# A change to a kernel

A Trainium2 kernel in raw Bass. Each change is traced through the code before it is run; then its result is given, and at the end why.

## The inputs

From the reference program:

~~~python
D_MODEL = 1024
BATCH = 1
SEQ = 512
DEPTH = 2
N_EVEN = (DEPTH + 1) // 2
N_ODD = DEPTH // 2
ALPHA = (2 * DEPTH) ** 0.25
BETA = (8 * DEPTH) ** -0.25
LN_EPS = 1e-5
SC_WIDTH = D_MODEL
SC_KERNEL = 3
SSM_INNER = D_MODEL
SSM_HEADDIM = 64
SSM_HEADS = SSM_INNER // SSM_HEADDIM
SSM_GROUPS = 2
SSM_STATE = 128
SSM_CONV = 4
SSM_CHUNK = 128
SSM_XBC = SSM_INNER + 2 * SSM_GROUPS * SSM_STATE
MIX0_IN = 3 * SC_WIDTH + SSM_INNER + SSM_XBC + SSM_HEADS
MIX0_OUT = SC_WIDTH + SSM_INNER
FOX_HEADS = 16
FOX_HEADDIM = D_MODEL // FOX_HEADS
FOX_WIDTH = FOX_HEADS * FOX_HEADDIM
FOX_IN = 3 * FOX_WIDTH + FOX_HEADS
FOX_BLOCK = 128
D_FF = 2816
FFN_KERNEL = 3
DEPTH_2 = 1
HEAD_DIM = 64
DIFF_HEADS = 8
DIFF_VDIM = 2 * HEAD_DIM
NSA_HEADS = 16
NSA_GROUPS = 4
NSA_HPG = NSA_HEADS // NSA_GROUPS
CMP_BLOCK = 32
CMP_STRIDE = 16
CMP_HIDDEN = 256
SEL_BLOCK = 64
SEL_TOP = 16
WINDOW = 512
FORCED_SCORE = 1e4
D_FF_2 = 4 * D_MODEL
ROPE_THETA = 10000.0
EPS = 1e-6
Q_BLOCK = 128
def setup_inputs(seed=0):
    out = dict(first_inputs(seed))
    for name, value in second_inputs(seed + 1).items():
        if name != "x":
            out[name + "_2"] = value
    return out
def setup_inputs(seed=0):
    import zlib
    import numpy as np
    out = dict(_drawn_inputs(seed))
    spreads = {}
    factors = {'ssm_conv_b': 5.913,
     'ssm_d': 2.97,
     'ssm_norm_g': 8.0,
     'ffn_conv_b': 8.0,
     'ln_mix_g_2': 3.545,
     'diff_q_norm_g_2': 6.493,
     'diff_k_norm_g_2': 6.451,
     'diff_lambda_q1_2': 7.604,
     'diff_lambda_k1_2': 6.443,
     'diff_lambda_q2_2': 3.028,
     'diff_subln_g_2': 7.355,
     'nsa_q_norm_g_2': 8.0,
     'nsa_k_norm_g_2': 8.0,
     'cmp_pos_k_2': 8.0,
     'cmp_pos_v_2': 3.751,
     'ln_mlp_g_2': 3.297}
    for name, (base, spread) in spreads.items():
        noise = np.random.default_rng([zlib.crc32(name.encode()), seed]).standard_normal(out[name].shape)
        drawn = base * np.exp(spread * noise) if base else spread * noise
        out[name] = __import__('jax').numpy.asarray(drawn.astype(out[name].dtype))
    for name, factor in factors.items():
        out[name] = (out[name] * factor).astype(out[name].dtype)
    return out
~~~

## The kernel

This version passes the check below. Parts that the changes do not touch are left out, as marked.

~~~python
import math
from collections import namedtuple
from contextlib import ExitStack
import numpy as np
import concourse.bass as bass
from concourse import mybir
F32, F32R, BF16 = mybir.dt.float32, mybir.dt.float32r, mybir.dt.bfloat16
ALU = mybir.AluOpType
ACT = mybir.ActivationFunctionType
AX = mybir.AxisListType.X
P = 128
SEQ, DM = 512, 1024
NC_ = SEQ // P
KT = DM // P
# ... lines 15 to 17 left out
HEADS, HD = 16, 64
# ... lines 19 to 21 left out
FT = DFF // P
# ... lines 23 to 26 left out
NSA_G = 4
HPG = HEADS // NSA_G
MASKED = -1e30
LAMBDA_INIT = 0.8 - 0.6 * math.exp(0.0)
ds = bass.ds
def build(nc, A, out):
# ... lines 33 to 43 left out
    def sems(prefix, names):
        return namedtuple(prefix, names)(*[sem(f"{prefix}_{n}") for n in names.split()])
# ... lines 46 to 57 left out
    X = place("X", [P, KT, SEQ])
    XH = place("XH", [P, KT, SEQ], F32R)
    XL = place("XL", [P, KT, SEQ], F32R)
    IDF = place("IDF", [P, P])
    ONES = place("ONES", [P, P])
    IDB = place("IDB", [P, P], BF16)
    MROW = place("MROW", [P, P], BF16)
    MCOL = place("MCOL", [P, P], BF16)
    PCOL = place("PCOL", [P, 608])
# ... lines 67 to 70 left out
    TINY = place("TINY", [P, 512])
    EPS = place("EPS", [P, 2])
    NM = place("NM", [P, 16])
    RS = place("RS", [P, 16])
    RW = place("RW", [P, 16])
# ... lines 76 to 79 left out
    GT = place("GT", [P, NC_, 48])
# ... lines 81 to 84 left out
    def a_(name, kb, shape, dt=F32):
        size = int(np.prod(shape[1:])) * (2 if dt == BF16 else 4)
        assert arena + kb * 1024 + size <= nc.sbuf_usable_end, (name, (nc.sbuf_usable_end - arena) / 1024)
        return place(name, shape, dt, at=arena + int(kb * 1024))
    PS = ctx.enter_context(nc.psum_tensor("PS", [P, 8, 512], F32))
    C_SC, C_SSM, C_SSMB, C_NG, C_MG2, C_ML2, C_SUB = 0, 24, 72, 84, 92, 100, 108
    C_LMG, C_LMB, C_LFG, C_LFB = 128, 144, 160, 176
    C_FW, C_FB = 256, 520
# ... lines 93 to 102 left out
    def lo(dve, b, U, i, u):
# ... lines 104 to 106 left out
    def mm3(pe, o, wh, wl, ah, al, first, last, rhs_is_weight=False):
# ... lines 108 to 125 left out
    def unit_tm(pe, b, U, i, u, banks, k0, before=None, tile_ready=None):
# ... lines 127 to 139 left out
    def flat(ap):
        return ap.rearrange("p a b -> p (a b)")
# ... lines 142 to 188 left out
    for name, U, bodies, _ in STREAM:
# ... lines 190 to 198 left out
    def loop(e, name, body, peel=0, peel_last=False):
        U, n = size[name]
        cut = n - 1 if (name == final or peel_last) else n
        for i in range(peel):
            body(i)
        if cut > peel:
            with e.Fori(peel, cut) as i:
                body(i)
        if cut < n and cut >= peel:
            body(n - 1)
    stage_end = sem("stage_end")
    passed = {}
    def barrier(e, key, wait=True):
# ... lines 212 to 394 left out
    def xbc_act(act):
        act.drain().then_inc(xb.copied, 4)
        act.drain().then_inc(xb.free, 4)
        def body(i):
            for u in range(5):
                if u < 4:
                    hi(act, first["xbc"], 4, i, u)
                    act.wait_ge(xb.conv, 4 * i + u + 1)
                    act.activation(XP[:, u, 3:3 + SEQ], PS[:, u, :], ACT.Copy).then_inc(xb.copied, 1)
# ... lines 404 to 450 left out
    def ln_act(act, s, g, b, split=True):
        square_act(act, s)
        act.wait_ge(s.ssq, s.at.ssq + KT)
        act.activation(LT[:, 3, :], PS[:, 1, :], ACT.Sqrt, bias=EPS[:, 0:1], scale=1.0 / DM).then_inc(s.std, 1)
# ... lines 455 to 460 left out
    def ln_dve(dve, s, g, b, split=True):
# ... lines 462 to 467 left out
        for m in range(KT):
            dve.tensor_tensor(X[:, m, :], X[:, m, :], LT[:, 2, :], ALU.subtract).then_inc(s.cent, 1)
# ... lines 470 to 476 left out
        for m in range(KT):
# ... lines 478 to 483 left out
            dve.tensor_tensor(XL[:, m, :], X[:, m, :], XH[:, m, :], ALU.subtract).then_inc(s.xl, 1)
    def rms_act(act, s, g):
        square_act(act, s)
        act.wait_ge(s.ssq, s.at.ssq + KT)
        act.activation(LT[:, 3, :], PS[:, 1, :], ACT.Sqrt, bias=EPS[:, 1:2], scale=1.0 / DM).then_inc(s.std, 1)
# ... lines 489 to 492 left out
    def rms_dve(dve, s, g, residual):
# ... lines 494 to 504 left out
        for m in range(KT):
# ... lines 506 to 509 left out
            dve.scalar_tensor_tensor(out=XL[:, m, :], in0=LT[:, (5, 6, 0, 1)[m % 4], :], scalar=PCOL[:, g + m:g + m + 1],
                                     in1=XH[:, m, :], op0=ALU.mult, op1=ALU.subtract).then_inc(s.xl, 1)
# ... lines 512 to 529 left out
        loop(pe, name, body, peel=1, peel_last=True)
# ... lines 531 to 550 left out
        loop(pe, name, body, peel=1)
    def ffn_up_act(act, l, s):
# ... lines 553 to 556 left out
        def body(i):
            for u in range(4):
                ring_step(hi, act, name, i, u)
                act.wait_ge(s.conv, s.at.conv + 4 * i + u + 1)
                act.activation(UP[:, u, 2:2 + SEQ], PS[:, u, :], ACT.Copy).then_inc(s.copied, 1)
                if u % 2:
# ... lines 563 to 566 left out
                    act.activation(FH[:, ds(2 * i + jj, 1), :], FY[:, jj:jj + 1, :], ACT.Copy).then_inc(s.hi, 1)
        loop(act, name, body)
    def ffn_up_dve(dve, l, s):
# ... lines 570 to 572 left out
        def body(i):
            for u in range(4):
# ... lines 575 to 577 left out
                col = C_FW + l * 132 + (u % 2) * FT + j
                dve.wait_ge(s.copied, s.at.copied + 4 * i + u + 5)
                tap = [PCOL[:, ds(col + 44 * t, 1)] for t in range(3)]
                bias = PCOL[:, ds(C_FB + l * 44 + (u % 2) * FT + j, 1)]
# ... lines 582 to 623 left out
    nr = [turn(nar, fm=1, copied=1) for _ in range(3)]
# ... lines 625 to 637 left out
    sd = sems("sd", "tr ev dt e w ln dta t1 scan t2 tot acs exps cb xdec st h yo ydone")
    V_, E_, W_, R_, Q_, LN_, DTA, DTV = t64
    DEC = a_("DEC", 63, [P, 4, 64])
    def ssd_pe(pe):
        narrow_pe(pe, nr[0], 4, SW[0], 0, 16, ACST).then_inc(sd.dt, 1)
# ... lines 643 to 647 left out
        for j in range(10):
# ... lines 649 to 653 left out
            last.then_inc(sd.tr, 1)
# ... lines 655 to 681 left out
    def ssd_act(act):
# ... lines 683 to 685 left out
        act.activation(E_, E_, ACT.Exp, scale=-1.0)
# ... lines 687 to 693 left out
        last.then_inc(sd.exps, 1)
    def ssd_dve(dve):
# ... lines 696 to 718 left out
        for j in range(10):
            dve.wait_ge(sd.tr, j + 1)
# ... lines 721 to 737 left out
        dve.wait_ge(sd.exps, 1)
# ... lines 739 to 769 left out
    sh = sems("sh", "sel bc e m y yd")
    def ssdh_pe(pe):
        with pe.Fori(0, GROUPS) as g:
            for i in range(4):
                n = 8 * g + 2 * i
                for hh in range(2):
                    pe.wait_ge(sh.sel, n + hh + 1)
                    pe.wait_ge(sh.e, n + hh + 1)
# ... lines 778 to 785 left out
                for hh in range(2):
                    pe.wait_ge(sh.m, n + hh + 1)
                    pe.wait_ge(sh.yd, n + hh + 1)
# ... lines 789 to 792 left out
    def ssdh_act(act):
        act.drain().then_inc(sh.e, 2)
        act.drain().then_inc(zs.left, 4)
        with act.Fori(0, GROUPS) as g:
            for i in range(4):
                n = 8 * g + 2 * i
                for hh in range(2):
                    act.wait_ge(sh.bc, n + hh + 1)
                    act.wait_ge(sh.yd, n + hh + 1)
                    for c in range(NC_):
                        last = act.activation(EM[:, hh, c * P:(c + 1) * P], PS[:, hh, c * P:(c + 1) * P], ACT.Exp,
                                              bias=DEC[:, 3, ds(c * 16 + n + hh, 1)])
# ... lines 805 to 809 left out
    def ssdh_dve(dve):
        dve.drain().then_inc(sh.yd, 2)
        with dve.Fori(0, GROUPS) as g:
            for i in range(4):
                n = 8 * g + 2 * i
                for hh in range(2):
                    dve.tensor_copy(SELB[:, hh, :],
                                    IDF[0:16, ds(n + hh, 1)].to_broadcast([HEADS, P])).then_inc(sh.sel, 1)
                for hh in range(2):
                    dve.wait_ge(sh.e, n + hh + 3)
# ... lines 820 to 822 left out
                for hh in range(2):
                    dve.wait_ge(sh.y, n + hh + 1)
# ... lines 825 to 838 left out
    def tm_copies(act, name, s, dst, q):
        act.wait_ge(unit_done, first[name] + 4 * q + 4)
        for c in range(NC_):
            act.activation(dst[:, c, 512 * q:512 * q + 512], PS[:, 4 * (q % 2) + c, :], ACT.Copy).then_inc(s.left, 1)
# ... lines 843 to 851 left out
    gn = sems("gn", "u ss std n tr hi lo")
    def gnorm_pe(pe):
        for f in range(KT):
            pe.wait_ge(gn.n, f // 4 + 1)
            if f >= 4:
                pe.wait_ge(gn.lo, f - 3)
            for c in range(NC_):
                last = pe.transpose(PS[:, f % 4, c * P:(c + 1) * P], YB[:, c, f * P:(f + 1) * P], IDF[:, :])
            last.then_inc(gn.tr, 1)
    def gnorm_act(act):
        for g in range(GROUPS):
            for c in range(NC_):
                act.wait_ge(gn.u, g * NC_ + c + 1)
                act.activation(XS[:, c, g * 512:(g + 1) * 512], YB[:, c, g * 512:(g + 1) * 512], ACT.Square,
                               accum_out=TINY[:, g * NC_ + c:g * NC_ + c + 1])
        act.drain()
        act.activation(TINY[:, 8:16], TINY[:, 0:8], ACT.Sqrt, bias=EPS[:, 0:1], scale=1.0 / 512).then_inc(gn.std, 1)
        for f in range(KT):
            act.wait_ge(gn.tr, f + 1)
            act.activation(YH[:, 8 + f, :], PS[:, f % 4, :], ACT.Copy,
                           scale=PCOL[:, C_NG + f:C_NG + f + 1]).then_inc(gn.hi, 1)
    def gnorm_dve(dve):
# ... lines 874 to 885 left out
        for f in range(KT):
            dve.wait_ge(gn.hi, f + 1)
            dve.scalar_tensor_tensor(out=YL[:, 8 + f, :], in0=PS[:, f % 4, :], scalar=PCOL[:, C_NG + f:C_NG + f + 1],
                                     in1=YH[:, 8 + f, :], op0=ALU.mult, op1=ALU.subtract).then_inc(gn.lo, 1)
    def foxqk_pe(pe):
        name, s = "foxqk", fq
        def body(i):
# ... lines 893 to 896 left out
            if at_start(i, 0):
                narrow_pe(pe, nr[1], 4, SW[0], 16, 32, NCUM).then_inc(fg.f, 1)
        loop(pe, name, body, peel=1)
    attn_s = shared("attn", "qz sc mx ex cb tr pt pv ov")
    NP = 4
    LAG = 3
    def attn_turn(loops, n, slots):
        m = loops * n
        return turn(attn_s, qz=loops, sc=m, mx=m, ex=m + slots, tr=m, pt=m, pv=m + 2, ov=m // NC_ + 2)
    def scores_pe(pe, bank, q, k, qb):
        n = (qb + 1) * P
        pe.matmul(PS[:, bank, 0:n], q, k(n), start=True, stop=False)
        return pe.matmul(PS[:, bank, qb * P:n], IDB[:, :], MROW[:, :], start=False, stop=True)
    def attn_pe(pe, s, loops, n, slots, scores, pblock, PTx, value, ready, width):
        pe.drain().then_inc(s.pv, 2)
        with pe.Fori(0, loops) as i:
            B = i * n
            pe.wait_ge(s.qz, s.at.qz + i + 1)
            for t in range(n + LAG + 1):
                if t < n:
                    if slots <= LAG:
                        pe.wait_ge(s.ex, s.at.ex + B + t + 1)
                    scores(i, t).then_inc(s.sc, 1)
                if LAG <= t < n + LAG:
                    k = t - LAG
                    pe.wait_ge(ready[0], ready[1] + B + k)
                    for b in range(k % 4 + 1):
                        last = pe.transpose(PS[:, 4 + k % 2, b * P:(b + 1) * P], pblock(k, b), IDF[:, :])
                    last.then_inc(s.tr, 1)
                if t > LAG:
                    k = t - LAG - 1
                    pe.wait_ge(s.pt, s.at.pt + B + k + 1)
                    if k % NC_ == 0:
                        pe.wait_ge(s.ov, s.at.ov + (n // NC_) * i + k // NC_ + 1)
                    o = slice((k % NC_) * width, (k % NC_ + 1) * width)
                    for b in range(k % 4 + 1):
                        last = pe.matmul(PS[:, 6 + k // NC_ % 2, o], PTx[:, k % 2, b * P:(b + 1) * P], value(i, k, b),
                                         start=b == 0, stop=b == k % 4)
                    last.then_inc(s.pv, 1)
    def attn_act(act, s, loops, n, slots, queries, exps, PTx):
        act.drain().then_inc(s.ex, slots)
        with act.Fori(0, loops) as i:
            B = i * n
            queries(i).then_inc(s.qz, 1)
            for t in range(n + LAG):
                if t >= LAG:
                    k = t - LAG
                    act.wait_ge(s.tr, s.at.tr + B + k + 1)
                    act.wait_ge(s.pv, s.at.pv + B + k + 1)
                    w = (k % 4 + 1) * P
                    act.activation(PTx[:, k % 2, 0:w], PS[:, 4 + k % 2, 0:w], ACT.Copy).then_inc(s.pt, 1)
                if t < n:
                    act.wait_ge(s.mx, s.at.mx + B + t + 1)
                    exps(t).then_inc(s.ex, 1)
    def attn_dve(dve, s, loops, n, maxima, output, combine=None):
        dve.drain().then_inc(s.ov, 2)
        with dve.Fori(0, loops) as i:
            B = i * n
            for t in range(n + LAG + 2):
                if t < n:
                    dve.wait_ge(s.sc, s.at.sc + B + t + 1)
                    maxima(t).then_inc(s.mx, 1)
                if combine is not None and 1 <= t <= n:
                    combine(B, t - 1).then_inc(s.cb, 1)
                k = t - LAG - 2
                if k >= 0 and k % NC_ == NC_ - 1:
                    dve.wait_ge(s.pv, s.at.pv + B + k + 3)
                    output(i, k // NC_).then_inc(s.ov, 1)
    def one_softmax(act, dve, PBx):
        def exps(t):
            w = (t % 4 + 1) * P
            return act.activation(PBx(t, 0, w), PS[:, t % 4, 0:w], ACT.Exp, bias=NM[:, t % 4:t % 4 + 1],
                                  accum_out=RS[:, t % 16:t % 16 + 1])
        def maxima(t):
# ... lines 971 to 976 stand in the diff
    QT = a_("QT", 64, [P, KT, SEQ])
    QZ = a_("QZ", 80, [P, 4, SEQ])
    PB = a_("PB", 88, [P, NP, SEQ])
    PT = a_("PT", 96, [P, 2, SEQ])
    NCUM = a_("NCUM", 100, [HEADS, SEQ])
    ONE16 = a_("ONE16", 102, [HEADS, SEQ])
    fq = turn(left_s, left=2 + 16)
    fv = turn(left_s, left=8)
    fg = sems("fg", "f w ln sp t1 cum row")
    fa = attn_turn(4, 16, 4)
# ... lines 987 to 1002 left out
    def foxqk_stage_act(act):
# ... lines 1004 to 1007 left out
        act.activation(E_, E_, ACT.Exp, scale=-1.0).then_inc(fg.ln, 1)
# ... lines 1009 to 1052 left out
    def head_queries(act, QZx, src, i):
        for h in range(4):
            last = act.activation(QZx[0:HD, h:h + 1, :], src[(h % 2) * HD:(h % 2 + 1) * HD, ds(2 * i + h // 2, 1), :],
                                  ACT.Copy)
        return last
    def fox_act(act):
        exps, _ = one_softmax(act, None, lambda t, a, b: PB[:, t % NP, a:b])
        attn_act(act, fa, 4, 16, 4, lambda i: head_queries(act, QZ, QT, i), exps, PT)
    def fox_dve(dve):
        def output(i, h):
            rw = RW[:, 4 * (h % 2):4 * (h % 2) + 4]
            dve.reciprocal(rw, RS[:, 4 * (h % 4):4 * (h % 4) + 4])
            dve.drain()
            return dve.tensor_tensor(OB[:, :, ds(i * 256 + h * HD, HD)],
                                     PS[:, 6 + h % 2, 0:256].rearrange("p (c d) -> p c d", c=NC_),
                                     rw.unsqueeze(2).to_broadcast([P, NC_, HD]), ALU.mult)
        _, maxima = one_softmax(None, dve, None)
        attn_dve(dve, fa, 4, 16, maxima, output)
    split_s = shared("split", "tr hi lo")
    def split_fm(src, dh, dl, gain=None, const=1.0):
        s = turn(split_s, tr=KT, hi=KT, lo=KT)
        def f_pe(pe):
            for f in range(KT):
                if f >= 4:
                    pe.wait_ge(s.lo, s.at.lo + f - 3)
                for c in range(NC_):
                    last = pe.transpose(PS[:, f % 4, c * P:(c + 1) * P], src[:, c, f * P:(f + 1) * P], IDF[:, :])
                last.then_inc(s.tr, 1)
        def f_act(act):
            for f in range(KT):
                act.wait_ge(s.tr, s.at.tr + f + 1)
                act.activation(dh[:, f, :], PS[:, f % 4, :], ACT.Copy,
                               scale=const if gain is None else gain).then_inc(s.hi, 1)
        def f_dve(dve):
            for f in range(KT):
                dve.wait_ge(s.hi, s.at.hi + f + 1)
                dve.scalar_tensor_tensor(out=dl[:, f, :], in0=PS[:, f % 4, :],
                                         scalar=const if gain is None else gain,
                                         in1=dh[:, f, :], op0=ALU.mult, op1=ALU.subtract).then_inc(s.lo, 1)
        return f_pe, f_act, f_dve, None
# ... lines 1093 to 1115 left out
    def head_ss_chunk(dve, t, ss, TMP):
        _, nh, w = t.shape
# ... lines 1118 to 1122 left out
    def heads_of(T, c0=0, c1=DM):
# ... lines 1124 to 1128 left out
    def rope_stage(items, TABC, TMP, tabs_at, load=False):
        s = turn(rope_s, tab=len(items), ss=1, rt=1)
        at = [0]
# ... lines 1132 to 1143 left out
        def f_dve(dve):
# ... lines 1145 to 1152 left out
            for k, (T, nh, RAB, _) in enumerate(items):
                for c in range(NC_):
                    rope_chunk(dve, T(c), T(c), nh, RAB, c, TINY[:, at[k] + c * nh:at[k] + (c + 1) * nh], TMP)
        return None, f_act, f_dve, f_pool
    fm_s = shared("fm", "tr ev")
    def to_fm(items, act_too=None, dve_too=None, pool_too=None):
        s = turn(fm_s, tr=len(items), ev=len(items))
        def f_pe(pe):
            for k, (src, _, _) in enumerate(items):
                if k >= 4:
                    pe.wait_ge(s.ev, s.at.ev + k - 3)
                for c in range(NC_):
                    last = pe.transpose(PS[:, k % 4, c * P:(c + 1) * P], src(c), IDF[:, :])
                last.then_inc(s.tr, 1)
        def f_act(act):
            for k, (_, dst, scale) in enumerate(items):
# ... lines 1169 to 1175 stand in the diff
            if act_too is not None:
                act_too(act)
        return f_pe, f_act, dve_too, pool_too
    def per(ap, n):
        return ap.rearrange("p (h d) -> p h d", h=n)
    TQ = a_("TQ", 0, [P, NC_, DM])
    TK = a_("TK", 16, [P, NC_, DM])
    DV = a_("DV", 32, [P, NC_, DM])
    DQF = a_("DQF", 48, [P, KT, SEQ])
    DKF = a_("DKF", 64, [P, KT, SEQ])
    OD = a_("OD", 16, [P, NC_, DM])
# ... lines 1187 to 1189 left out
    TMPD = a_("TMPD", 86, [P, DM])
# ... lines 1191 to 1196 left out
    dl = sems("dl", "a b")
# ... lines 1198 to 1210 left out
    def lam_act(act):
        act.wait_ge(dl.a, 1)
        act.activation(LAM[:, 3:5], LAM[:, 1:3], ACT.Exp).then_inc(dl.b, 1)
# ... lines 1214 to 1230 left out
    def diff_act(act):
        def exps(t):
            w = (t % 4 + 1) * P
            for hh in range(2):
                r, q = 2 * (t % 2) + hh, 2 * (t % NP) + hh
                last = act.activation(PBD[:, q, 0:w], PS[:, r, 0:w], ACT.Exp, bias=NM[:, r:r + 1],
                                      accum_out=RS[:, q:q + 1])
            return last
        attn_act(act, da, 4, 8, 2, lambda i: diff_queries(act, i), exps, PTD)
    def diff_dve(dve):
        def maxima(t):
# ... lines 1242 to 1245 left out
        def combine(B, t):
            w, q = (t % 4 + 1) * P, 2 * (t % NP)
            dve.wait_ge(da.ex, da.at.ex + B + t + 3)
# ... lines 1249 to 1255 left out
        def output(i, h):
            return dve.tensor_copy(OD[:, :, ds(i * 256 + h * P, P)],
                                   PS[:, 6 + h % 2, :].rearrange("p (c d) -> p c d", c=NC_))
        attn_dve(dve, da, 4, 8, maxima, output, combine)
    sl = sems("sl", "ss rt")
    TMPS = a_("TMPS", 32, [P, DM])
    def subln_act(act, step):
        if step == NC_:
            act.wait_ge(sl.ss, 1)
            act.activation(TINY[:, 64:96], TINY[:, 0:32], ACT.Sqrt, bias=EPS[:, 1:2], scale=1.0 / P).then_inc(sl.rt, 1)
    def subln_dve(dve, step):
# ... lines 1267 to 1272 left out
            return
        if step == NC_:
            dve.wait_ge(sl.rt, 1)
            dve.reciprocal(TINY[:, 0:32], TINY[:, 64:96])
            dve.drain()
            dve.tensor_scalar(TINY[:, 0:32], TINY[:, 0:32], 1.0 - LAMBDA_INIT, None, ALU.mult)
            dve.drain()
        c = step - NC_
        dve.tensor_tensor(head(c), head(c), TINY[:, c * 8:(c + 1) * 8].unsqueeze(2).to_broadcast([P, 8, P]),
# ... lines 1282 to 1292 stand in the diff
    RH = a_("RH", 80, [P, 16, P])
    HV = a_("HV", 40, [P, 2, NSA_G, 4, 32])
    VBD = a_("VBD", 84, [P, NSA_G, 4 * HD])
    CKT = a_("CKT", 72, [P, 4, 2, HD])
    cm = sems("cm", "w tr kc2 rh hid gel out ss rt kn kt pos")
    def cmp_dma(act):
        for n, (w1, w2_, pos) in enumerate((("cmp_k_w1_2", "cmp_k_w2_2", "cmp_pos_k_2"),
                                            ("cmp_v_w1_2", "cmp_v_w2_2", "cmp_pos_v_2"))):
            act.dma_start(CW[n][:, :, :], A[w1][0].rearrange("(k p) c -> p k c", p=P)).then_inc(cm.w, 16)
# ... lines 1302 to 1305 left out
    def cmp_pe(pe):
        pe.wait_ge(cm.w, 16 * 7)
        pe.transpose(PS[:, 5, 0:32], CPROW[:, :], IDF[0:32, 0:32]).then_inc(cm.pos, 1)
        for n in range(2):
# ... lines 1310 to 1313 left out
            last.then_inc(cm.tr, 1)
# ... lines 1315 to 1328 left out
        pe.transpose(PS[:, 6, 0:P], CKT[:, 3, :, :].rearrange("p a d -> p (a d)"), IDF[:, :]).then_inc(cm.kt, 1)
# ... lines 1330 to 1335 left out
    def cmp_act(act):
        for n in range(2):
            act.wait_ge(cm.tr, n + 1)
# ... lines 1339 to 1348 left out
        act.activation(LAM[:, 5:6], LAM[:, 6:7], ACT.Sqrt, bias=EPS[:, 1:2], scale=1.0 / HD).then_inc(cm.rt, 1)
# ... lines 1350 to 1356 left out
    def cmp_dve(dve):
# ... lines 1358 to 1375 left out
        dve.tensor_reduce(LAM[:, 6:7], CKT[:, 0, 1, :], AX, ALU.add).then_inc(cm.ss, 1)
# ... lines 1377 to 1389 left out
            dve.tensor_tensor(CKT[:, 3, a, :], CKT[:, 1, 0, :], CKT[:, 1, 1, :], ALU.add)
        dve.drain().then_inc(cm.kn, 1)
        dve.wait_ge(cm.hid, 2)
        dve.memset(VBD[:, :, :], 0.0)
        dve.drain()
        dve.wait_ge(cm.out, 2)
        for a in range(4):
            rows_ = slice(32 * a, 32 * a + 32)
            dve.tensor_copy(VBD[rows_, :, a * HD:(a + 1) * HD], per(PS[rows_, 7, 0:256], NSA_G))
# ... lines 1399 to 1407 stand in the diff
        for g in range(NSA_G):
            for r in range(2):
                half = slice(r * HD, (r + 1) * HD)
                for k in range(2 * NC_):
                    qb, j = divmod(k, 2)
# ... lines 1413 to 1435 stand in the diff
        act.drain().then_inc(ca.sig, 1)
        for g in range(NSA_G):
            act.wait_ge(ca.m, g + 1)
# ... lines 1439 to 1448 stand in the diff
        pool.affine_select(out=CMASK[:, :, :], in_=CMASK[:, :, :], compare_op=ALU.is_ge, fill=MASKED,
                           base=-(CMP_BLOCK - 1), pattern=[[P, NC_], [-CMP_STRIDE, 32]], channel_multiplier=1)
        pool.drain().then_inc(ca.mask, 1)
    def cattn_dve(dve):
        n = NC_ * HPG
        narrow_dve(dve, nr[2], 6, 48, GFM)
        dve.wait_ge(ca.mask, 2)
        dve.wait_ge(ca.sig, 1)
        def over(ap, k):
            return ap.unsqueeze(2).to_broadcast([P, k, 32])
        for g in range(NSA_G):
            sc, mx = SC[g], TINY[:, n * g:n * (g + 1)]
            dve.wait_ge(ca.sc, g + 1)
            for r in range(2):
                dve.tensor_tensor(sc.rearrange("p (a b two) k -> p a b two k", a=NC_, two=2)[:, :, :, r, :],
# ... lines 1464 to 1470 left out
            dve.tensor_tensor(sc, sc, over(mx, n), ALU.subtract)
            dve.drain().then_inc(ca.m, 1)
        dve.wait_ge(ca.ex, NSA_G)
        total, inv, scale = (TINY[:, k * NCH:(k + 1) * NCH] for k in (1, 2, 3))
        for g in range(NSA_G):
            dve.tensor_reduce(total[:, n * g:n * (g + 1)], SC[g], AX, ALU.add)
        dve.drain()
        dve.tensor_scalar(total, total, 1e-30, None, ALU.max)
        dve.drain()
        dve.reciprocal(inv, total)
        dve.drain()
        for g in range(NSA_G):
            dve.tensor_tensor(scale[:, n * g:n * (g + 1)].rearrange("p (a b) -> p a b", a=NC_),
                              inv[:, n * g:n * (g + 1)].rearrange("p (a b) -> p a b", a=NC_),
                              GT[:, :, 12 * g:12 * g + 10:3], ALU.mult)
        dve.drain()
# ... lines 1487 to 1537 stand in the diff
    def merge_pe(pe):
        def body(i):
            for u in range(8):
                jj = u // 4
# ... lines 1542 to 1549 stand in the diff
                jj = u // 4
                ring_step(hi, act, "merge", i, u)
                if u % 4 >= 2:
                    act.wait_ge(mg.free, 2 * i + jj + 1)
                    act.wait_ge(unit_done, first["merge"] + 8 * i + u + 1)
                    act.activation(SG[:, 2 * jj + u % 4 - 2, :], PS[:, u, :], ACT.Sigmoid).then_inc(mg.sig, 1)
                if u % 4 == 3:
                    act.wait_ge(mg.y, 2 * i + jj + 1)
                    act.activation(MXH[:, ds(2 * i + jj, 1), :], MT[:, 2 * jj:2 * jj + 1, :],
                                   ACT.Copy).then_inc(mg.hi, 1)
        loop(act, "merge", body)
    def merge_dve(dve):
        dve.drain().then_inc(mg.free, 2)
        def body(i):
            for u in range(8):
# ... lines 1565 to 1568 left out
                dve.wait_ge(mg.sig, 2 * (2 * i + jj) + 2)
                dve.wait_ge(unit_done, first["merge"] + 8 * i + u + 1)
# ... lines 1571 to 1584 left out
    def mlp_up(name, s, add=None, after=None):
# ... lines 1586 to 1595 left out
        def f_act(act):
            act.drain().then_inc(s.relu, 2)
            def body(i):
                for u in range(2):
# ... lines 1600 to 1604 left out
                    act.activation(MH[:, ds(2 * i + u, 1), :], RL[:, 2 + u:3 + u, :], ACT.Copy).then_inc(s.hi, 1)
# ... lines 1606 to 1621 left out
    def add_banks(dve, done):
        for m in range(KT):
            dve.tensor_tensor(X[:, m, :], X[:, m, :], PS[:, m, :], ALU.add).then_inc(done, 1)
# ... lines 1625 to 1627 left out
    fin = sems("fin", "half add tr out st")
    OT = a_("OT", 0, [P, NC_, DM])
    r0, r1 = (turn(norm_s, cent=KT, sq=KT, ssq=KT, std=1, tmp=KT, hi=KT, xl=KT) for n in range(2))
    def tm_stage(name, s, dst, loads=None, rope=None, after=None, behind=None, beside=None):
# ... lines 1632 to 1644 left out
        T, nh, RAB, gain, TABC, tabs_at, TMP = rope
# ... lines 1646 to 1650 left out
        def f_act(act):
            if loads is not None:
                loads(act)
            for p in range(U * bodies):
# ... lines 1655 to 1657 left out
                if p % 2 == 0 and c < NC_:
                    act.wait_ge(r.ss, r.at.ss + c + 1)
                    act.activation(TINY[:, 256 + c * nh:256 + (c + 1) * nh], TINY[:, c * nh:(c + 1) * nh], ACT.Sqrt,
                                   bias=EPS[:, 1:2], scale=1.0 / HD).then_inc(r.rt, 1)
# ... lines 1662 to 1681 left out
    def finish_pe(pe):
        for f in range(KT):
# ... lines 1684 to 1688 left out
            last.then_inc(fin.tr, 1)
    def finish_dve(dve):
        add_banks(dve, fin.add)
        for f in range(KT):
            dve.wait_ge(fin.tr, f + 1)
            dve.tensor_copy(OT[:, :, f * P:(f + 1) * P],
                            PS[:, f % 4, :].rearrange("p (c t) -> p c t", c=NC_)).then_inc(fin.out, 1)
    def stages(e, kind):
        fns = STAGES[kind]
        for k, fn in enumerate(fns):
            if fn is not None:
                fn(e)
            barrier(e, kind, wait=not (kind == "pe" and plan[k][-1] == AHEAD))
    AHEAD = "ahead"
    plan = [
# ... lines 1704 to 1733 left out
        (lambda e: ssq_pe(e, r0), lambda e: rms_act(e, r0, C_MG2), lambda e: rms_dve(e, r0, C_MG2, False), None, AHEAD),
        tm_stage("dq", dq, TQ, after=r0, loads=lambda act: load_table(act, TABD)) + (AHEAD,),
        tm_stage("dk", dk, TK, rope=(heads_of(TQ), 16, RABQ, "dq", TABD, 16, TMPD), behind="tm") + (AHEAD,),
        tm_stage("dv", dvs, DV, rope=(heads_of(TK), 16, RABK, "dk", TABD, 16, TMPD), behind="tm"),
        to_fm([(lambda c, f=f: TQ[:, c, f * P:(f + 1) * P], DQF[:, f, :], SCALE) for f in range(KT)]
              + [(lambda c, f=f: TK[:, c, f * P:(f + 1) * P], DKF[:, f, :], 1.0) for f in range(KT)],
              lam_act, lam_dve, zero_halves),
        (diff_pe, diff_act, diff_dve, None),
        tm_stage("nq", nq, TQ, loads=lambda act: (load_table(act, TABN), cmp_dma(act)),
                 beside=(subln_act, subln_dve)),
        split_fm(OD, YDH, YDL, gain=PCOL[:, C_SUB:C_SUB + 1]),
        tm_stage("nkv", nkv, T3, rope=(heads_of(TQ), 16, RABN, "nq", TABN, 32, TMPN)),
        (cmp_pe, cmp_act, cmp_dve, None),
        rope_stage([(heads_of(T3, 512, 768), 4, RABKS, "ks"), (heads_of(T3, 1024, 1280), 4, RABKW, "kw")],
# ... lines 1748 to 1758 stand in the diff
        (lambda e: ssq_pe(e, r1), lambda e: rms_act(e, r1, C_ML2), lambda e: rms_dve(e, r1, C_ML2, True), None, AHEAD),
        mlp_up("mupa", ua, after=r1) + (AHEAD,),
        (lambda e: kmajor_pe(e, "mdna", MH, ML, (ua.relu, ua.at.relu + 2 + 16)), lambda e: split_only(hi, e, "mdna"),
         lambda e: split_only(lo, e, "mdna"), None),
        mlp_up("mupb", ub, add=fin.half) + (AHEAD,),
        (lambda e: kmajor_pe(e, "mdnb", MH, ML, (ub.relu, ub.at.relu + 2 + 16)), lambda e: split_only(hi, e, "mdnb"),
         lambda e: split_only(lo, e, "mdnb"), None),
    ]
    plan.append((finish_pe, None, finish_dve, None))
    STAGES = {k: [p[j] for p in plan] for j, k in enumerate(("pe", "act", "dve", "pool"))}
    block = ctx.enter_context(nc.Block())
    @block.sync
    def _(sp):
# ... lines 1772 to 1791 left out
    def _(pool):
        stages(pool, "pool")
    @block.scalar
    def _(act):
# ... lines 1796 to 1798 left out
    def _(dve):
        stages(dve, "dve")
    @block.tensor
    def _(pe):
        stages(pe, "pe")
    ctx.close()
def constants():
    half = HD // 2
    inv = np.float32(10000.0) ** (-np.arange(half, dtype=np.float32) / np.float32(half))
# ... lines 1808 to 1820 left out
    for name, value in {**inputs, **constants()}.items():
# ... lines 1822 to 1828 left out
~~~

## The check

Each version is built for the chip and then run in the instruction-level simulator with its race detector on. The run must end, and the outputs must be finite and agree with the reference within bounds. A version can fail by a data race, a semaphore race, a deadlock, NaN or inf, wrong values, a read of memory that it has not written, or a refusal by the build. The simulator fills memory that was never written with NaN and refuses most reads of bytes that still belong to an earlier tile.

## Change 1, to the kernel above

~~~diff
--- before.py
+++ after.py
@@ -971,6 +971,167 @@
             w = (t % 4 + 1) * P
             return dve.tensor_reduce(NM[:, t % 4:t % 4 + 1], PS[:, t % 4, 0:w], AX, ALU.max, negate=True)
         return exps, maxima
+    SUBS = (((3, 0),), ((2, 0), (0, 384)), ((1, 0),))
+    POFF = (0, 128, 384, 768)
+    NMCOL = {3: 0, 0: 2, 2: 4, 1: 6}
+    CHUNKS = (((0, 0, 0),), ((0, 1, 0), (0, 3, 384)), ((1, 0, 0),), ((1, 1, 0), (1, 3, 384)),
+              ((0, 2, 0), (1, 2, 256)))
+    PTAT = {0: (0, 0), 1: (1, 0), 3: (1, 384)}
+    def pt_of(PTx, hh, b):
+        n = SEQ - b * P
+        if b == 2:
+            return PTx[:, 4, 256 * hh:256 * hh + n]
+        chunk, at = PTAT[b]
+        return PTx[:, 2 * hh + chunk, at:at + n]
+    def pair_sems(prefix):
+        return sems(prefix, "qk sc mx ex rw nr tr pa pd pv oa od")
+    def pair_scores_pe(pe, s, t, sub, query, key, bias=None):
+        i = 3 * t + sub
+        if i >= 2:
+            pe.wait_ge(s.ex, i - 1)
+        banks = [2 * (i % 2) + hh for hh in range(2)]
+        for hh in range(2):
+            for k, (qb, c0) in enumerate(SUBS[sub]):
+                d = c0 + qb * P
+                pe.matmul(PS[:, banks[hh], d:d + P], IDB[:, :], MROW[:, :], start=k == 0, stop=False,
+                          skip_group_check=True)
+        for qb, c0 in SUBS[sub]:
+            n = (qb + 1) * P
+            if bias is not None:
+                for hh in range(2):
+                    pe.matmul(PS[:, banks[hh], c0:c0 + n], *bias(t, hh, n), start=False, stop=False,
+                              skip_group_check=True)
+            for hh in range(2):
+                last = pe.matmul(PS[:, banks[hh], c0:c0 + n], query(t, hh, qb), key(t, hh, n), start=False,
+                                 stop=True, skip_group_check=True)
+        last.then_inc(s.sc, 1)
+    def pair_turn_pe(pe, s, t, chunk, Px):
+        j = 5 * t + chunk
+        if chunk == 0:
+            pe.wait_ge(s.nr, 3 * t + 3)
+        if j >= 2:
+            before = chunk - 2 if chunk >= 2 else chunk + 3
+            done = t if chunk >= 2 else t - 1
+            if before in (0, 2):
+                pe.wait_ge(s.pa, 2 * done + before // 2 + 1)
+            else:
+                pe.wait_ge(s.pd, 3 * done + {1: 1, 3: 2, 4: 3}[before])
+        for hh, b, at in CHUNKS[chunk]:
+            for qb in range(b, NC_):
+                c = at + (qb - b) * P
+                last = pe.transpose(PS[:, 4 + j % 2, c:c + P], Px[:, t % 2, hh, POFF[qb] + b * P:POFF[qb] + (b + 1) * P],
+                                    IDF[:, :])
+        last.then_inc(s.tr, 1)
+    def pair_values_pe(pe, s, t, o, opens, PTx, value):
+        pe.wait_ge(s.pa, 2 * t + 2)
+        pe.wait_ge(s.pd, 3 * t + 3)
+        for b in range(NC_):
+            for hh in range(2):
+                last = pe.matmul(PS[64 * hh:64 * hh + 64, 6 + o % 2, b * P:SEQ], value(t, hh, b), pt_of(PTx, hh, b),
+                                 start=opens and b == 0, stop=b == NC_ - 1, skip_group_check=True)
+        last.then_inc(s.pv, 1)
+    def pair_pe(pe, s, n, Px, PTx, query, key, value, bias=None, first_values=None, per_out=1):
+        for t in range(n + 2):
+            if t < n:
+                pe.wait_ge(s.qk, t // per_out + 1)
+                pair_scores_pe(pe, s, t, 0, query, key, bias)
+            if t >= 2:
+                k = t - 2
+                o = k // per_out
+                if k % per_out == 0 and o >= 2:
+                    pe.wait_ge(s.od, o - 1)
+                if k % per_out == 0 and first_values is not None:
+                    first_values(pe, o)
+                pair_values_pe(pe, s, k, o, k % per_out == 0 and first_values is None, PTx, value)
+            if t < n:
+                pair_scores_pe(pe, s, t, 1, query, key, bias)
+            if 1 <= t <= n:
+                for chunk in range(3):
+                    pair_turn_pe(pe, s, t - 1, chunk, Px)
+            if t < n:
+                pair_scores_pe(pe, s, t, 2, query, key, bias)
+            if 1 <= t <= n:
+                for chunk in range(3, 5):
+                    pair_turn_pe(pe, s, t - 1, chunk, Px)
+    def pair_exps_act(act, s, t, sub, Px):
+        i = 3 * t + sub
+        act.wait_ge(s.mx, i + 1)
+        if sub == 0 and t >= 2:
+            act.wait_ge(s.tr, 5 * (t - 2) + 5)
+        for qb, c0 in SUBS[sub]:
+            n = (qb + 1) * P
+            for hh in range(2):
+                col = 8 * (t % 2) + NMCOL[qb] + hh
+                last = act.activation(Px[:, t % 2, hh, POFF[qb]:POFF[qb] + n], PS[:, 2 * (i % 2) + hh, c0:c0 + n],
+                                      ACT.Exp, bias=NM[:, col:col + 1], accum_out=RS[:, col:col + 1])
+        last.then_inc(s.ex, 1)
+    def pair_copy(e, s, t, chunk, PTx):
+        e.wait_ge(s.tr, 5 * t + chunk + 1)
+        if t:
+            e.wait_ge(s.pv, t)
+        return PTx[:, chunk, :], PS[:, 4 + (5 * t + chunk) % 2, :]
+    def pair_act(act, s, n, Px, PTx, output, per_out=1):
+        for t in range(n + 2):
+            if t < n:
+                pair_exps_act(act, s, t, 0, Px)
+                pair_exps_act(act, s, t, 1, Px)
+            if t >= 2 and (t - 2) % per_out == per_out - 1:
+                act.wait_ge(s.pv, t - 1)
+                output((t - 2) // per_out).then_inc(s.oa, 1)
+            if 1 <= t <= n:
+                for chunk in (0, 2):
+                    act.activation(*pair_copy(act, s, t - 1, chunk, PTx), ACT.Copy).then_inc(s.pa, 1)
+            if t < n:
+                pair_exps_act(act, s, t, 2, Px)
+    def pair_maxima_dve(dve, s, t, sub):
+        i = 3 * t + sub
+        dve.wait_ge(s.sc, i + 1)
+        for qb, c0 in SUBS[sub]:
+            n = (qb + 1) * P
+            for hh in range(2):
+                col = 8 * (t % 2) + NMCOL[qb] + hh
+                last = dve.tensor_reduce(NM[:, col:col + 1], PS[:, 2 * (i % 2) + hh, c0:c0 + n], AX, ALU.max, negate=True)
+        last.then_inc(s.mx, 1)
+    def pair_weights_dve(dve, s, t, sub):
+        i = 3 * t + sub
+        dve.wait_ge(s.ex, i + 1)
+        if t >= 2:
+            dve.wait_ge(s.nr, i - 5)
+        c0, w = ((0, 2), (2, 4), (6, 2))[sub]
+        c0 += 8 * (t % 2)
+        dve.reciprocal(RW[:, c0:c0 + w], RS[:, c0:c0 + w]).then_inc(s.rw, 1)
+    def pair_dve(dve, s, n, PTx, output, per_out=1):
+        for t in range(n + 2):
+            if t < n:
+                pair_maxima_dve(dve, s, t, 0)
+            if 1 <= t <= n:
+                pair_weights_dve(dve, s, t - 1, 2)
+            if t < n:
+                pair_maxima_dve(dve, s, t, 1)
+                pair_weights_dve(dve, s, t, 0)
+            if t >= 2 and (t - 2) % per_out == per_out - 1:
+                o = (t - 2) // per_out
+                dve.wait_ge(s.oa, o + 1)
+                output(o).then_inc(s.od, 1)
+            if 1 <= t <= n:
+                dve.tensor_copy(*pair_copy(dve, s, t - 1, 1, PTx)).then_inc(s.pd, 1)
+            if t < n:
+                pair_maxima_dve(dve, s, t, 2)
+                pair_weights_dve(dve, s, t, 1)
+            if 1 <= t <= n:
+                for chunk in (3, 4):
+                    dve.tensor_copy(*pair_copy(dve, s, t - 1, chunk, PTx)).then_inc(s.pd, 1)
+    def pair_pool(pool, s, n, Px, gate=None):
+        for t in range(n):
+            for sub in range(3):
+                pool.wait_ge(s.rw, 3 * t + sub + 1)
+                for qb, _ in SUBS[sub]:
+                    for hh in range(2):
+                        col = 8 * (t % 2) + NMCOL[qb] + hh
+                        p = Px[:, t % 2, hh, POFF[qb]:POFF[qb] + (qb + 1) * P]
+                        pool.tensor_scalar(p, p, RW[:, col:col + 1], 1.0 if gate is None else gate(t, hh, qb),
+                                           ALU.mult, ALU.mult)
+                pool.drain().then_inc(s.nr, 1)
     KZ = a_("KZ", 0, [P, HEADS, SEQ])
     VT = a_("VT", 32, [P, NC_, DM])
     OB = a_("OB", 48, [P, NC_, DM])
@@ -1169,7 +1330,8 @@
                 act.wait_ge(s.tr, s.at.tr + k + 1)
                 if isinstance(dst, tuple):
                     for h, d in enumerate(dst):
-                        last = act.activation(d[0:HD, :], PS[h * HD:(h + 1) * HD, k % 4, :], ACT.Copy)
+                        for to in range(2):
+                            last = act.activation(d[to * HD:(to + 1) * HD, :], PS[h * HD:(h + 1) * HD, k % 4, :], ACT.Copy)
                     last.then_inc(s.ev, 1)
                 else:
                     act.activation(dst, PS[:, k % 4, :], ACT.Copy, scale=scale).then_inc(s.ev, 1)
@@ -1282,11 +1444,11 @@
                           ALU.mult)
     T3 = a_("T3", 16, [P, NC_, 6 * NSA_G * HD])
     QF = a_("QF", 40, [P, KT, SEQ])
-    KF = [a_("KSF", 56, [P, NSA_G, SEQ]), a_("KWF", 64, [P, NSA_G, SEQ])]
+    KD = [a_("KSD", 56, [P, NSA_G, SEQ]), a_("KWD", 64, [P, NSA_G, SEQ])]
+    VN = [a_("VSN", 80, [P, NC_, NSA_G * HD]), a_("VWN", 0, [P, NC_, NSA_G * HD])]
     TABN, RABN, TMPN = a_("TABN", 72, [P, NC_, 2, HD]), a_("RABN", 74, [P, NC_, 2, HD]), a_("TMPN", 76, [P, DM])
     TABKN, TMPK = a_("TABKN", 64, [P, NC_, 2, HD]), a_("TMPK", 60, [P, DM])
     RABKS, RABKW = a_("RABKS", 56, [P, NC_, 2, HD]), a_("RABKW", 58, [P, NC_, 2, HD])
-    ON = a_("ON", 0, [P, NC_, DM])
     nq, nkv = turn(left_s, left=8), turn(left_s, left=12)
     CW = [a_("CWK", 40, [P, 16, CMP_HIDDEN]), a_("CWV", 56, [P, 16, CMP_HIDDEN])]
     KC2 = a_("KC2", 72, [P, NSA_G, SEQ])
@@ -1399,9 +1561,9 @@
     NCH = NSA_G * NC_ * HPG
     SC = [T3[:, g, 0:512].rearrange("p (n k) -> p n k", k=32) for g in range(NSA_G)]
     CMASK = T3[:, 0, 512:512 + P].rearrange("p (c n) -> p c n", c=NC_)
-    PTC = a_("PTC", 72, [P, 2, SEQ])
+    PTC = a_("PTC", 72, [P, NSA_G, SEQ])
     GFM = PTC[:, 0, :]
-    ca = sems("ca", "gate sig mask sc m ex p tr pt o od")
+    ca = sems("ca", "gate sig mask sc m ex p tr pt")
     def cattn_pe(pe):
         narrow_pe(pe, nr[2], 6, SW[1], 0, 48, GFM).then_inc(ca.gate, 1)
         pe.wait_ge(ca.sig, 1)
@@ -1413,23 +1575,13 @@
                     last = pe.matmul(PS[:, g + 4 * r, k * 32:(k + 1) * 32],
                                      QF[half, 2 * g + j, qb * P:(qb + 1) * P], KCF[half, g, :], start=True, stop=True)
             last.then_inc(ca.sc, 1)
-        for g in range(NSA_G + 1):
-            if g < NSA_G:
-                pe.wait_ge(ca.p, g + 1)
-                if g >= 2:
-                    pe.wait_ge(ca.pt, g - 1)
-                for qb in range(NC_):
-                    last = pe.transpose(PS[:, g % 2, qb * P:(qb + 1) * P], T3[:, g, qb * P:(qb + 1) * P], IDF[:, :])
-                last.then_inc(ca.tr, 1)
-            if g:
-                q = g - 1
-                pe.wait_ge(ca.pt, q + 1)
-                if q >= 2:
-                    pe.wait_ge(ca.od, q - 1)
-                for qb in range(NC_):
-                    last = pe.matmul(PS[:, 2 + 2 * (q % 2) + qb // 2, (qb % 2) * 256:(qb % 2) * 256 + 256],
-                                     PTC[:, q % 2, qb * P:(qb + 1) * P], VBD[:, q, :], start=True, stop=True)
-                last.then_inc(ca.o, 1)
+        for g in range(NSA_G):
+            pe.wait_ge(ca.p, g + 1)
+            if g >= 2:
+                pe.wait_ge(ca.pt, g - 1)
+            for qb in range(NC_):
+                last = pe.transpose(PS[:, g % 2, qb * P:(qb + 1) * P], T3[:, g, qb * P:(qb + 1) * P], IDF[:, :])
+            last.then_inc(ca.tr, 1)
     def cattn_act(act):
         act.wait_ge(ca.gate, 1)
         act.activation(GT[:, :, :], PS[:, 7, 0:192].rearrange("p (c k) -> p c k", c=NC_), ACT.Sigmoid)
@@ -1439,10 +1591,10 @@
             act.activation(SC[g], SC[g], ACT.Exp).then_inc(ca.ex, 1)
         for g in range(NSA_G):
             act.wait_ge(ca.tr, g + 1)
-            if g >= 2:
-                act.wait_ge(ca.o, g - 1)
-            act.activation(PTC[:, g % 2, :], PS[:, g % 2, :], ACT.Copy).then_inc(ca.pt, 1)
+            act.activation(PTC[:, g, :], PS[:, g % 2, :], ACT.Copy).then_inc(ca.pt, 1)
     def cattn_pool(pool):
+        for b in range(2):
+            pool.tensor_copy(VN[b][:, :, :], T3[:, :, 768 + 512 * b:1024 + 512 * b])
         pool.memset(CMASK[:, :, :], 0.0)
         pool.drain().then_inc(ca.mask, 1)
         pool.wait_ge(ca.mask, 1)
@@ -1487,51 +1639,43 @@
         for g in range(NSA_G):
             dve.tensor_tensor(SC[g], SC[g], over(scale[:, n * g:n * (g + 1)], n), ALU.mult)
             dve.drain().then_inc(ca.p, 1)
-        for g in range(NSA_G):
-            dve.wait_ge(ca.o, g + 1)
-            for b in range(2):
-                dve.tensor_copy(ON[:, 2 * b:2 * b + 2, g * 256:(g + 1) * 256],
-                                PS[:, 2 + 2 * (g % 2) + b, :].rearrange("p (a k) -> p a k", a=2))
-            dve.drain().then_inc(ca.od, 1)
-    QZN = a_("QZN", 76, [P, HPG, SEQ])
-    PTN = a_("PTN", 72, [P, 2, SEQ])
-    OTMP = a_("OTMP", 84, [P, NC_, HD])
-    NSTEP = HPG * 2 * NC_
-    na = attn_turn(NSA_G, NSTEP, 4)
-    def pn(t, a, b):
-        return T3[:, t % NP, a:b]
-    def zero_rows(pool):
-        for T in (KF[0], KF[1], QZN):
-            pool.memset(T[HD:P, :, :], 0.0)
+    PN = a_("PN", 16, [P, 2, 2, 1280])
+    PTN = a_("PTN", 4, [P, 5, SEQ])
+    NPAIR = HEADS // 2
+    na = pair_sems("na")
     def nsa_pe(pe):
-        attn_pe(pe, na, NSA_G, NSTEP, 4,
-                lambda g, t: scores_pe(pe, t % 4, QZN[:, t // 8, (t % 4) * P:(t % 4 + 1) * P],
-                                       lambda n: flat(KF[t // 4 % 2][:, ds(g, 1), 0:n]), t % 4),
-                lambda k, b: pn(k, b * P, (b + 1) * P), PTN,
-                lambda g, k, b: T3[:, b, ds(768 + 512 * (k // 4 % 2) + HD * g, HD)], (na.ex, na.at.ex + 4 + 1), HD)
+        def query(t, hh, qb):
+            return QF[HD * hh:HD * hh + HD, t // 2, qb * P:(qb + 1) * P]
+        def key(t, hh, n):
+            return KD[t % 2][HD * hh:HD * hh + HD, t // 4, 0:n]
+        def value(t, hh, b):
+            return VN[t % 2][:, b, HD * (t // 4):HD * (t // 4 + 1)]
+        def compressed(pe, o):
+            pe.matmul(PS[:, 6 + o % 2, :], VBD[:, o // 2, (o % 2) * P:(o % 2 + 1) * P], PTC[:, o // 2, :],
+                      start=True, stop=False, skip_group_check=True)
+        pair_pe(pe, na, 2 * NPAIR, PN, PTN, query, key, value, None, compressed, 2)
     def nsa_act(act):
-        exps, _ = one_softmax(act, None, pn)
-        attn_act(act, na, NSA_G, NSTEP, 4, lambda g: head_queries(act, QZN, QF, g), exps, PTN)
+        act.drain().then_inc(na.qk, NPAIR)
+        pair_act(act, na, 2 * NPAIR, PN, PTN, lambda o: act.activation(QF[:, o, :], PS[:, 6 + o % 2, :], ACT.Copy), 2)
     def nsa_dve(dve):
-        def output(g, q):
-            hh, branch = q // 2, q % 2
-            inv, rw = (RW[:, 8 * (q % 2) + r:8 * (q % 2) + r + 4] for r in (0, 4))
-            dve.reciprocal(inv, RS[:, 4 * (q % 4):4 * (q % 4) + 4])
-            dve.drain()
-            dve.tensor_tensor(rw.unsqueeze(2), inv.unsqueeze(2),
-                              GT[:, :, ds(12 * g + 3 * hh + 1 + branch, 1)], ALU.mult)
-            dve.drain()
-            dve.tensor_tensor(OTMP[:, :, :], PS[:, 6 + q % 2, 0:256].rearrange("p (c d) -> p c d", c=NC_),
-                              rw.unsqueeze(2).to_broadcast([P, NC_, HD]), ALU.mult)
-            dve.drain()
-            o = ON[:, :, ds(g * 256 + hh * HD, HD)]
-            return dve.tensor_tensor(o, o, OTMP[:, :, :], ALU.add)
-        _, maxima = one_softmax(None, dve, None)
-        attn_dve(dve, na, NSA_G, NSTEP, maxima, output)
+        pair_dve(dve, na, 2 * NPAIR, PTN, lambda o: dve.drain(), 2)
+    def nsa_pool(pool):
+        def gate(t, hh, qb):
+            col = 3 * (2 * (t // 2) + hh) + 1 + t % 2
+            return GT[:, qb, col:col + 1]
+        pair_pool(pool, na, 2 * NPAIR, PN, gate)
+    ny = sems("ny", "hi lo")
+    def ysplit_act(act):
+        for j in range(KT):
+            act.activation(YNH[:, j, :], QF[:, j, :], ACT.Copy).then_inc(ny.hi, 1)
+    def ysplit_dve(dve):
+        for j in range(KT):
+            dve.wait_ge(ny.hi, j + 1)
+            dve.tensor_tensor(YNL[:, j, :], QF[:, j, :], YNH[:, j, :], ALU.subtract).then_inc(ny.lo, 1)
     YNH = a_("YNH", 16, [P, KT, SEQ], F32R)
-    YNL = a_("YNL", 32, [P, KT, SEQ], F32R)
-    MXH = a_("MXH", 48, [P, KT, SEQ], F32R)
-    MXL = a_("MXL", 64, [P, KT, SEQ], F32R)
+    YNL = a_("YNL", 56, [P, KT, SEQ], F32R)
+    MXH = a_("MXH", 32, [P, KT, SEQ], F32R)
+    MXL = a_("MXL", 72, [P, KT, SEQ], F32R)
     SG = a_("SG", 0, [P, 4, SEQ])
     MT = a_("MT", 8, [P, 4, SEQ])
     mg = sems("mg", "sig y hi free")
@@ -1542,8 +1686,10 @@
                 if u % 4 == 0:
                     pe.wait_ge(mg.free, 2 * i + jj + 1)
                 ah, al = ((YDH, YDL), (YNH, YNL), (XH, XL), (XH, XL))[u % 4]
+                if isinstance(i, int) and u == 1:
+                    pe.wait_ge(ny.lo, KT)
                 unit_fm(pe, first["merge"], 8, i, u, PS[:, u, :], ah, al)
-        loop(pe, "merge", body)
+        loop(pe, "merge", body, peel=1)
     def merge_act(act):
         def body(i):
             for u in range(8):
@@ -1748,11 +1894,11 @@
                    TABKN, TMPK, 48, load=True),
         to_fm([(lambda c, f=f: TQ[:, c, f * P:(f + 1) * P], QF[:, f, :], SCALE) for f in range(KT)]
               + [(lambda c, b=b, j=j: T3[:, c, 512 + 512 * b + j * P:512 + 512 * b + (j + 1) * P],
-                  (KF[b][:, 2 * j, :], KF[b][:, 2 * j + 1, :]), 1.0) for b in range(2) for j in range(2)],
-              pool_too=zero_rows),
+                  (KD[b][:, 2 * j, :], KD[b][:, 2 * j + 1, :]), 1.0) for b in range(2) for j in range(2)],
+              ),
         (cattn_pe, cattn_act, cattn_dve, cattn_pool),
-        (nsa_pe, nsa_act, nsa_dve, None),
-        split_fm(ON, YNH, YNL),
+        (nsa_pe, nsa_act, nsa_dve, nsa_pool),
+        (None, ysplit_act, ysplit_dve, None, AHEAD),
         (merge_pe, merge_act, merge_dve, None),
         (lambda e: kmajor_pe(e, "out2", MXH, MXL), lambda e: split_only(hi, e, "out2"),
          lambda e: split_only(lo, e, "out2"), None),
~~~

### Trace

1. Hunks in order.
 - New `pair_*` helpers: scores in PSUM banks 0-3, transposes in 4-5, outputs in 6-7; twelve semaphores; NM, RS and RW columns 0-15.
 - `to_fm`: a tuple destination now gets both 64-partition halves.
 - Names: `KF` becomes `KD` (56, 64); new `VN` (80, 0); `ON` is gone.
 - `PTC` grows to four slots (72-80); `ca.o` and `ca.od` are removed.
 - `cattn_pe` and `cattn_act`: value matmuls leave; `cattn_pool` copies T3 values to `VN`.
 - `cattn_dve` loses its ON copies; `nsa_*` is rewritten; `PN` at 16, `PTN` at 4; `ny` and ysplit are new.
 - `YNL`, `MXH`, `MXL` move; `merge_pe` peels one body and waits `ny.lo`.
 - Plan: `zero_rows` leaves, nsa gains a pool function, ysplit replaces `split_fm`.

2. Layout in KiB during nsa: VN[1] 0-4 (4·256·4 B), PTN 4-14, PN 2·2·1280·4 = 20 so 16-36, QF 40-56, KD 56-72, PTC 72-80, VN[0] 80-84, VBD 84-88. All are disjoint. T3 (16-40) dies under PN, but its values are copied out in the cattn stage, one barrier earlier. Could `KCF`, whose line is left out, lie under the new writes of cattn? The old code zeroed QZN (76-84, upper partitions) before cattn read `KCF[half]` on both halves, and TQ (0-16) lived until `to_fm`. Neither range can hold it.

3. Values: T3 columns `768 + 512 * b` match the old `768+512*(k // 4 % 2)`. CMASK takes columns 512-639 and SC 0-511 of T3, so the pool copy meets no writer. It is an SBUF-to-SBUF copy, legal for Pool.

4. `to_fm`: `for to in range(2)` writes `d[0:64]` and `d[64:128]` from `PS[h*HD:...]`. Every KD byte read later is therefore written, and `key` on either half finds group 2j+h. `t // 4` gives the group for t = 0..15.

5. Scores, sub 1: i = 3t+1, banks 2·(i%2)+hh. Mask matmuls go to columns 256-383 (`start=True`) and 384-511 (`start=False`). By the Trainium skill's PSUM page, the first clears the bank's bits; later writes overwrite where clear and add where set. The qb=2 query covers 0-383, adding over 256-383; qb=0 covers 384-511. Correct. The halves hh=0 and hh=1 use row groups 0-63 and 64-127; do they meet in one bank? No: `banks[hh]` differs.

6. Score reuse: `pe.wait_ge(s.ex, i - 1)` means exps of i-2 ended; these followed `mx`, hence both readers of that bank are done. NM and RS columns: sub 0 has 0-1, sub 1 has 2-5, sub 2 has 6-7, plus 8 for odd t; the weights slices (0,2),(2,4),(6,2) agree. RW reuse: `s.nr, i - 5` covers the same sub of t-2 (index i-6). RS reuse: exps wait `mx`, issued on VectorE after the weights of t-2.

7. Px reuse: exps at t=2 wait tr ≥ 5, all five turns of t=0. Transposes of t=0 wait nr ≥ 3, all of Pool's scaling. POFF intervals 0-128, 128-384, 384-768, 768-1280 fit 1280.

8. Turns: chunks fill 512, 384+128, 512, 384+128 and 256+256 columns, so the whole-bank copy reads nothing stale. `pt_of` finds b=0 in chunk 2hh, b=1 and b=3 in 2hh+1, b=2 in chunk 4. Bank 4+j%2: chunk 0 of t=1 (j=5) reuses j=3, chunk 3 of t=0, and waits pd ≥ 2; pd counts chunks 1, 3, 4 as 1, 2, 3. Chunk 2 of t=0 waits pa ≥ 1, chunk 0. Correct.

9. Is there a cycle? At a middle t=5, PE issues scores(5,0) after ex ≥ 14, then values(3) after pa ≥ 8 and pd ≥ 12, whose copies stand in the others' turn 4. scores(5,1) waits ex ≥ 15, the end of ACT's turn 4. The first turn of 4 waits nr ≥ 15, from weights(4,2), which VectorE does after maxima(5,0), already scored. Chunk 2 needs ACT's copy of chunk 0, after exps(5,1), whose maxima need only scores(5,1), already issued. ACT's output needs pv ≥ 4, given by values(3). VectorE waits `oa` and then copies chunk 1, which chunk 3 needs. No edge points backwards. At the ends, t=0 skips the early waits by `j >= 2` and `if t:`; t=17 does values(15), pv 16 and output 7.

10. Output: `compressed` opens bank 6+o%2 with `start=True` over 128 partitions and 512 columns. VBD columns `(o % 2) * P` are heads 2o and 2o+1 inside group o//2, with PTC slot o//2 holding (head, block) by token. Branch matmuls add at partitions 64hh in separate column tiles, which the skill's PSUM page allows in one bank. Gate column 3·head+1+branch equals the old `12*g + 3*hh + 1 + branch`. Bank reuse at o=2 waits od ≥ 1, raised after `oa`. Could output o overwrite a query still needed? pv ≥ 2o+2 comes after scores of t=2o+1, the last to read `QF[:, o, :]`.
 `stop` falls only on b=3, whose columns are 384-511. The skill's PSUM page says the last flag has no effect on the chip; these calls carry `skip_group_check=True`. How the builder treats that argument is not printed.

11. Removed waits in cattn: `ca.o` guarded PTC slot reuse; with `PTC[:, g, :]` nothing is reused. `ca.od` guarded banks 2-5, no longer written after scores. Transposes at g=2 still wait pt ≥ 1. GFM shares slot 0, but `ca.tr` follows `ca.p`, which follows `ca.sig`, after its reader.

12. Operands on Pool: `pool.tensor_scalar` takes SBUF p, RW column and GT column, all fp32, no PSUM. The RW column is ordered by `rw`; GT is from the earlier stage.

13. ysplit: ACT writes YNH 16-32 (PN is dead) and VectorE YNL 56-72 (KD is dead). QF is read in both; MXH 32-48 overlaps QF only in merge, after ACT and VectorE pass the barrier. PE runs ahead: unit u=0 reads YDH, u=1 waits `ny.lo` ≥ 8, which follows `ny.hi`. `peel=1` makes i=0 an int, so the wait is emitted once before the loop. u=0 waits `mg.free`, raised by VectorE after the barrier; PE's own signal there does not wait, so no cycle forms. MXL 72-88 meets neither YNL nor SG/MT. The bodies of `barrier` and `unit_fm` are left out.

14. Forecast: no fault follows from the printed lines. The riskiest access is the single-buffered PTN, rewritten by two engines while PE multiplies from it; `e.wait_ge(s.pv, t)` closes it. The remaining doubt is the builder's handling of partial groups, and the hidden lines. A pass is expected.

Verdict before the run: it passes the check (chance of passing: 80 in 100).

### Result

The version passed the check.

## Why change 1 passed

A near version failed with a data race:

~~~text
RaceCondition: Single-core race (core 0)
WRITE(VWN_143) without proper synchronization with prior op READ(TQ_122) which is PE instruction #7803, but this WRITE is only synchronized with PE instructions through #7802.
Prior Instruction I-12002 :  PE Matmult wait:S[stage_end]>=124 out=[dt.float32@PS_set:[[4096, 128], [1, 128]]] in=[dt.float32@IDF_55_set:[[128, 128], [1, 128]], dt.float32@TQ_122_set:[[4096, 128], [1, 128]]] start_tensor_calc=True stop_tensor_calc=True is_transpose=True tile_size=(128, 128) tile_position=(0, 0) 
Current Instruction I-1151 :  PL TensorCopy out=[dt.float32@VWN_143_set:[[1024, 128], [1, 1024]]] in=[dt.float32@T3_138_set+1280:[[6144, 128], [1536, 4], [1, 256]]] 
~~~

From that version to this one:

~~~diff
--- before.py
+++ after.py
@@ -1594,4 +1594,6 @@
             act.activation(PTC[:, g, :], PS[:, g % 2, :], ACT.Copy).then_inc(ca.pt, 1)
     def cattn_pool(pool):
+        for b in range(2):
+            pool.tensor_copy(VN[b][:, :, :], T3[:, :, 768 + 512 * b:1024 + 512 * b])
         pool.memset(CMASK[:, :, :], 0.0)
         pool.drain().then_inc(ca.mask, 1)
@@ -1642,7 +1644,4 @@
     NPAIR = HEADS // 2
     na = pair_sems("na")
-    def values_pool(pool):
-        for b in range(2):
-            pool.tensor_copy(VN[b][:, :, :], T3[:, :, 768 + 512 * b:1024 + 512 * b])
     def nsa_pe(pe):
         def query(t, hh, qb):
@@ -1897,5 +1896,5 @@
               + [(lambda c, b=b, j=j: T3[:, c, 512 + 512 * b + j * P:512 + 512 * b + (j + 1) * P],
                   (KD[b][:, 2 * j, :], KD[b][:, 2 * j + 1, :]), 1.0) for b in range(2) for j in range(2)],
-              pool_too=values_pool),
+              ),
         (cattn_pe, cattn_act, cattn_dve, cattn_pool),
         (nsa_pe, nsa_act, nsa_dve, nsa_pool),
~~~

The place that could most easily have broken is the copy of the values into `VN`. `VN[1]` is `a_("VWN", 0, [P, NC_, NSA_G * HD])`, 4·256·4 B = 4 KiB at offset 0. `TQ` also starts at offset 0, so `VWN` covers `TQ[:, 0, :]` (1024·4 B). The `to_fm` stage's transposes read `TQ[:, c, f * P:(f + 1) * P]`.

In the passing version the two `pool.tensor_copy` calls (one line in a loop over `b`) open `cattn_pool`, one stage later. `stages` calls `barrier` after every stage, and its `wait` is false only for PE on an `AHEAD` entry, so Pool enters `cattn_pool` after a waiting barrier. The body of `barrier` is not printed.

The near version had the same copies in `values_pool`, passed as `pool_too=values_pool`, so they ran inside the `to_fm` stage with no wait on that stage's PE reads. The message names this pair: I-12002, a PE transpose reading `TQ_122`, and I-1151, the Pool copy writing `VWN_143`, synchronized with PE only through #7802 when #7803 was needed. The deciding rule, from the message, is that a write must be ordered after an earlier read of the same bytes by another engine. The overlap comes from the code. The old `zero_rows` in that slot wrote `KF` and `QZN`, never `TQ`.

The trace in hindsight. The forecast was right. Step 2 decided it: the copies sit in the cattn stage, and TQ "lived until `to_fm`". Step 2 used that fact only to place `KCF`; it never set `VWN` against `TQ` as a write after a read, and step 14 named `PTN` as the riskiest access instead, so the real risk closes only by implication. Step 13 rested on the left-out bodies of `barrier` and `unit_fm`, step 2 on the unseen line of `KCF`, and step 10 left the builder's handling of `skip_group_check=True` open. The result settles that builder doubt and the simulator's ordering across the barrier. Chip behaviour was not run.

To carry over. When a copy into a buffer laid over an older one is placed in a stage, check whether another engine still reads the older buffer in that same stage, and whether a waiting barrier or semaphore stands between them.
